# A change to a kernel

A Trainium2 kernel in raw Bass. Each change is traced through the code before it is run; then its result is given, and at the end why.

## The inputs

From the reference program:

~~~python
D_MODEL = 1024
BATCH = 1
SEQ = 256
DEPTH = 2
CHUNK = 64
N_MIXERS = 2
N_A_LAYERS = (DEPTH + 1) // 2
N_B_LAYERS = DEPTH // 2
EPS = 1e-6
RET_HEADS = 4
RET_QK_DIM = D_MODEL // RET_HEADS
RET_V_DIM = 2 * RET_QK_DIM
RET_V_WIDTH = RET_HEADS * RET_V_DIM
RET_IN_WIDTH = 2 * D_MODEL + 2 * RET_V_WIDTH
ROPE_BASE = 10000.0
SGU_BLOCK = 128
SGU_GROUPS = 8
SGU_FFN = 6 * D_MODEL
SGU_HALF = SGU_FFN // 2
SGU_GROUP_DIM = SGU_HALF // SGU_GROUPS
PEER_HEADS = 8
PEER_NKEYS = 128
PEER_EXPERTS = PEER_NKEYS * PEER_NKEYS
PEER_KEY_DIM = 256
PEER_HALF = PEER_KEY_DIM // 2
PEER_TOPK = 16
PEER_TOKEN_BLOCK = 128
DEPTH_2 = 1
MEM_LEN = 256
ATT_WIDTH = D_MODEL // 2
HEAD_DIM = 64
N_ATT_HEADS = ATT_WIDTH // HEAD_DIM
CONV_WIDTH = D_MODEL - ATT_WIDTH
CONV_K = 3
DILATED_PATTERNS = ((128, 1), (512, 4), (2048, 16))
N_MEM_HEADS = 4
MEM_HEAD_DIM = D_MODEL // N_MEM_HEADS
D_FF = 4 * D_MODEL
NORM_EPS = 1e-6
NEG_INF = -1e30
IN_COLS = 3 * ATT_WIDTH + 3 * CONV_WIDTH
def setup_inputs(seed=0):
    out = dict(first_inputs(seed))
    for name, value in second_inputs(seed + 1).items():
        if name != "x":
            out[name + "_2"] = value
    return out
def setup_inputs(seed=0):
    import zlib
    import numpy as np
    out = dict(_drawn_inputs(seed))
    spreads = {}
    factors = {'sgu_b_in': 4.619,
     'sgu_ln_g': 4.043,
     'sgu_ln_b': 7.774,
     'g_mix_2': 3.757,
     'g_attn_out_2': 8.0,
     'g_conv_out_2': 8.0,
     'g_xattn_2': 8.0,
     'g_mem_2': 8.0,
     'g_mlp_2': 4.993,
     'g_final_2': 2.736}
    for name, (base, spread) in spreads.items():
        noise = np.random.default_rng([zlib.crc32(name.encode()), seed]).standard_normal(out[name].shape)
        drawn = base * np.exp(spread * noise) if base else spread * noise
        out[name] = __import__('jax').numpy.asarray(drawn.astype(out[name].dtype))
    for name, factor in factors.items():
        out[name] = (out[name] * factor).astype(out[name].dtype)
    return out
~~~

## The kernel

This version passes the check below. Parts that the changes do not touch are left out, as marked.

~~~python
import collections
from contextlib import ExitStack
import numpy as np
import concourse.bass as bass
from concourse import mybir
F32 = mybir.dt.float32
F32R = mybir.dt.float32r
BF16 = mybir.dt.bfloat16
I32 = mybir.dt.int32
U32 = mybir.dt.uint32
ALU = mybir.AluOpType
ACT = mybir.ActivationFunctionType
AX_X = mybir.AxisListType.X
P = 128
D = 1024
S = 256
TT = S // P
KD = D // P
# ... lines 19 to 33 left out
HD = 64
# ... lines 35 to 40 left out
BK = 4
ROW_SLOTS = 8
DOTS = 16
DIAGS = 4
STEPS = 16
# ... lines 46 to 76 left out
def pick_slots():
    opened = 2 * [{0: (0, 1, 2, 3, 4, 6, 7), OPEN_AT: (5,)}]
    at, before, held = [], [], {}
# ... lines 80 to 91 left out
MODS = [(0, 1), (0, 0), (1, 0), (1, 1), (0, 2), (0, 3), (0, 4), (0, 5), (1, 2), (1, 3), (1, 4), (1, 5)]
# ... lines 93 to 96 left out
def ada_places():
    place, before, held = [], [], {}
# ... lines 99 to 141 left out
def two_blocks(nc, w, out):
    MATS = matrices(w)
    blocks, first_block_of = [], {}
# ... lines 145 to 149 left out
    SUM = sums_in_order()
# ... lines 151 to 166 left out
    with ExitStack() as ctx:
        def sb(name, shape, dt=F32):
            return ctx.enter_context(nc.sbuf_tensor(name, shape, dt))
        def sem(name):
            return ctx.enter_context(nc.semaphore(name))
# ... lines 172 to 199 left out
        hT_high, hT_low = at("hT_high", 0, KD, S, dt=F32R), at("hT_low", 2048, KD, S, dt=F32R)
        hT = (hT_high, hT_low)
        first_rows = [at(f"first{k}", (8192 + 2048 * k) if k < 7 else 2048, 2, D) for k in range(KD)]
# ... lines 203 to 205 left out
        r_qT, r_kT = at("r_qT", 4096, KD, S), at("r_kT", 6144, KD, S)
# ... lines 207 to 212 left out
        p_s, p_qT, p_keysT = at("p_s", 4096, TT, 2048), at("p_qT", 18432, 2, 4, S), at("p_keysT", 20480, 16, P)
# ... lines 214 to 235 left out
        m_kT = nc.alloc_sbuf_tensor_at("m_kT", [P, KD, S], F32, offset=mod_base + 8192)[:]
# ... lines 237 to 242 left out
        b_mT = (at("b_m_high", 12296, KD, S, dt=F32R), at("b_m_low", 14344, KD, S, dt=F32R))
# ... lines 244 to 246 left out
        n_qT, n_p, n_pT = at("n_qT", 6144, KD, S), at("n_p", 8192, 2, TT, S), at("n_pT", 9216, 2, TT, S)
        n_oT = (at("n_o_high", 10240, KD, S, dt=F32R), at("n_o_low", 12288, KD, S, dt=F32R))
        f_a = (at("f_a_high", 4096, 32, S, dt=F32R), at("f_a_low", 12288, 32, S, dt=F32R))
        f_t, f_out = at("f_t", 20480, 2, 4, S), at("f_out", 20480, TT, D)
        part, ss_last = ms, hp[1][:, 0:TT]
        final_gain, mix_gain, x_gain, f_gain, out_gain = gain[:, 0, :], mod[:, 1, 1, :], gain[:, 1, :], gain[:, 0, :], gain[:, 1, :]
        pair = [ctx.enter_context(nc.psum_tensor(f"pair{i}", [P, 2, 512], F32)) for i in range(3)]
        small = [ctx.enter_context(nc.psum_tensor(f"small{i}", [P, 512], F32)) for i in range(2)]
        w_in = [sem(f"w_in{i}") for i in range(R)]
        w_high, w_low = sem("w_high"), sem("w_low")
        t_high = sem("t_high")
        w_used = sem("w_used")
        sum_ready = sem("sum_ready")
        sum_taken = [sem(f"sum_taken{i}") for i in range(3)]
        small_ready = sem("small_ready")
        small_taken = [sem(f"small_taken{i}") for i in range(2)]
        x_in, c_in, cst_in, bias_in = sem("x_in"), sem("c_in"), sem("cst_in"), sem("bias_in")
# ... lines 264 to 269 stand in the diff
        first_in = [sem(f"first_in{k}") for k in range(KD)]
        first_bias_in, first_used = sem("first_bias_in"), sem("first_used")
        ada_in = {a: sem(f"ada_in_{a[0]}{a[1]}") for a in ada_rows}
        ada_used, bias_zero = sem("ada_used"), sem("bias_zero")
        mod_gain_in, mod_gain_used = sem("mod_gain_in"), sem("mod_gain_used")
        kv_ready, kv_taken, mem_gain_in = sem("kv_ready"), sem("kv_taken"), sem("mem_gain_in")
        rope_ang, rope_raw, rope_ready = sem("rope_ang"), sem("rope_raw"), sem("rope_ready")
        scores_ready = sem("scores_ready")
        y_sq, y_ms, y_root, yg_ready = sem("y_sq"), sem("y_ms"), sem("y_root"), sem("yg_ready")
        keys_in = sem("keys_in")
# ... lines 280 to 296 left out
            def did(ins, signal=step, value=None):
                if signal is step:
                    count[0] += 1
                    value = count[0]
                ins.then_inc(signal, 1)
                pending[signal.name] = (signal, value)
# ... lines 303 to 307 left out
        def wait_block_free(eng, old):
            if old in ends_sum:
                which, value = ends_sum[old]
                eng.wait_ge(kv_ready if which == "kv" else sum_ready, value)
            else:
                eng.wait_ge(w_used, old + 1 - sum(e <= old for e in ends_sum))
        def block_after(mat, n):
            return min(mat_ends[mat + (n,)][0] + 2, limit - 1)
        def taken_sum(name):
            i = SUM[name]
            return sum_taken[i % 3], i // 3 + 1
        def taken_small(name):
            i = SMALL[name]
            return small_taken[i % 2], i // 2 + 1
        def sum_of(name):
            return pair[SUM[name] % 3]
        def small_of(name):
            return small[SMALL[name] % 2]
        kv_pair = (SUM[("peer", 1, 1)] + 1) % 3
# ... lines 327 to 338 left out
        def load_ada(eng, j):
            (l, part), k, old = MODS[2 + j // KD], j % KD, ADA_BEFORE[j]
            if old is not None:
                eng.wait_ge(ada_used, old + (1 if old % KD == KD - 1 else 2))
            if j == 0:
                eng.wait_ge(first_used, KD)
            if ADA_AT[j] == ("arena", 21504) and j // KD == 9:
# ... lines 346 to 348 left out
            eng.dma_start(ada_rows[ADA_AT[j]], w["ada_w"][l, k * P:(k + 1) * P, part * D:(part + 1) * D]).then_inc(ada_landed[j][0], 16)
        def mod_of(v):
            l, part = MODS[v]
# ... lines 352 to 358 left out
        def wait_mod(eng, v):
            for half in range(2):
                eng.wait_ge(*taken_small(("mod", v, half)))
# ... lines 362 to 380 left out
        def _(pool):
            def load_gain(dst, row, signal):
                pool.dma_start(dst, bc(row.rearrange("(a d) -> a d", a=1), [P, D])).then_inc(signal, 16)
            def gathers(l):
                for s in range(TT * PICKS):
                    if s % TOPK == 0:
                        pool.wait_ge(idx_ready, l * UNITS + s // TOPK + 1)
                    if s == OPEN_AT:
                        pool.wait_ge(small_ready, SMALL[("scores", l, 3, TT - 1)] + 1)
# ... lines 390 to 405 left out
            def convolution():
# ... lines 407 to 419 left out
                pool.wait_ge(*taken_sum(("w_in", 3)))
# ... lines 421 to 425 left out
            def load_gain_and_bias(v):
                l, part = MODS[v]
# ... lines 428 to 432 left out
                if v > 2:
                    pool.wait_ge(ada_used, KD * (v - 3) + 1)
                if v == 8:
                    pool.wait_ge(bias_zero, 3)
                pool.dma_start(bias_row[0:1, :], w["ada_b"][l:l + 1, part * D:(part + 1) * D]).then_inc(bias_in, 16)
# ... lines 438 to 466 left out
        def _(pe):
            def open_sum(name):
                i = SUM[name]
                if i >= 3:
                    pe.wait_ge(sum_taken[i % 3], i // 3)
            def open_small(name):
                i = SMALL[name]
                if i >= 2:
                    pe.wait_ge(small_taken[i % 2], i // 2)
            def split(i):
                pe.wait_ge(w_low, i + 1)
                return ring_high[:, high_at[i]], ring_low[:, i % R]
            def tile_of(lhs, k, t):
                return lhs[:, t, k, :] if len(lhs.shape) == 4 else lhs[:, k, t * P:(t + 1) * P]
            def tile_product(acc, mat, n, step, kb, lhs, t, first, last):
                high, low = split(first_block_of[mat + (n,)] + step)
                for k in range(BK):
                    kk = kb * BK + k
                    a_high, a_low = tile_of(lhs[0], kk, t), tile_of(lhs[1], kk, t)
                    for j, (a, b) in enumerate(((a_high, high), (a_high, low), (a_low, high))):
                        mm = nc.tensor.matmul(acc[:, t, :], a, b[:, k, :], start=(first and k == 0 and j == 0),
                                              stop=(last and k == BK - 1 and j == 2))
                return mm
            def rows_product(name, mat, n, lhs, kt, before=None, apart=0):
# ... lines 491 to 495 left out
                for step in range(len(order) - apart):
                    if before:
                        before(order[step])
                    for t in range(TT):
                        mm = tile(step, t)
                    mm.then_inc(sum_ready if step == end else w_used, 1)
                for t in range(TT if apart else 0):
                    for step in range(len(order) - apart, len(order)):
                        if before and t == 0:
                            before(order[step])
                        mm = tile(step, t)
                        if t == TT - 1:
                            mm.then_inc(sum_ready if step == end else w_used, 1)
                    if t == 0:
                        mm.then_inc(half_ready, 1)
            def columns_product(name, mat, n, rhs, kt=KD, before=None, parts=None, during=None):
                parts = range(kt // BK) if parts is None else parts
                if 0 in parts:
                    open_sum(name)
                acc = sum_of(name)
                for kb in parts:
                    if before:
                        before(kb)
                    i = first_block_of[mat + (n,)] + kb
                    high, low = split(i)
                    for nt in range(4):
                        if during and kb == 0:
                            during(nt)
                        for k in range(BK):
                            kk = kb * BK + k
                            n_tile = slice(nt * P, (nt + 1) * P)
                            for j, (a, b) in enumerate(((high, rhs[0]), (high, rhs[1]), (low, rhs[0]))):
                                mm = nc.tensor.matmul(acc[:, nt // 2, nt % 2 * S:(nt % 2 + 1) * S], a[:, k, n_tile], b[:, kk, :],
                                                      start=(kk == 0 and nt % 2 == 0 and j == 0), stop=(kk == kt - 1 and j == 2),
                                                      skip_group_check=True)
                    mm.then_inc(sum_ready if kb == kt // BK - 1 else w_used, 1)
            def sum_mod(v):
                if v < 2:
                    pe.wait_ge(first_used, KD)
                    rows = first_rows[KD - 1][:, 1 - v, :]
                else:
                    pe.wait_ge(ada_used, (v - 1) * KD)
                    rows = summed(v)
                for half in range(2):
                    name = ("mod", v, half)
                    open_small(name)
                    nc.tensor.matmul(small_of(name)[:, :], ones[:], rows[:, half * 512:(half + 1) * 512],
                                     start=True, stop=True).then_inc(small_ready, 1)
# ... lines 544 to 548 left out
            def turn_group(n, h, t, g):
# ... lines 550 to 552 left out
                for k in range(4):
                    mm = nc.tensor.transpose(small_of(name)[:, k * P:(k + 1) * P],
                                             h[:, t, (4 * g + k) * P:(4 * g + k + 1) * P], ident[:])
                mm.then_inc(small_ready, 1)
            def turn_rows(n, h, tiles=range(TT)):
                for t in tiles:
                    if t == TT - 1:
                        keep_running(("hT", n, t, 0), FILL.get(n, 0))
                    for g in range(2):
                        turn_group(n, h, t, g)
            def first_tile(n, name, mat, c, step):
                if step == 0:
                    open_sum(name)
                    for g in range(2):
                        pe.wait_ge(*taken_small(("hT", n, 0, g)))
                tile_product(sum_of(name), mat, c, step, step, hT, 0, step == 0, step == 1)
            def second_tile(n, name, mat, c):
                for step in range(2):
                    pe.wait_ge(*taken_small(("hT", n, 1, step)))
                    tile_product(sum_of(name), mat, c, step, step, hT, 1, step == 0, step == 1).then_inc(sum_ready if step else w_used, 1)
            def turn_late(n, h):
                def do(nt):
                    if nt >= 2:
                        turn_group(n, h, nt - 2, 1)
                return do
            def parts_of_hT(n):
                def wait(kb):
                    for t in range(TT):
                        pe.wait_ge(*taken_small(("hT", n, t, kb)))
                return wait
            def wait_hT(n):
                for t in range(TT):
                    for g in range(2):
                        pe.wait_ge(*taken_small(("hT", n, t, g)))
            def retention():
                for c in range(4):
                    columns_product(("ret_in", c), ("ret_in",), c, hT, before=parts_of_hT(0))
                for c in range(4, 12):
                    if c in (6, 8, 10):
                        sum_mod(c // 2 - 1)
                    rows_product(("ret_in", c), ("ret_in",), c, hT, KD)
                sum_mod(5)
                for h in range(RET_HEADS):
                    name = ("ret_s", h)
                    pe.wait_ge(*taken_sum(("ret_in", h // 2)))
                    pe.wait_ge(*taken_sum(("ret_in", 2 + h // 2)))
                    pe.wait_ge(rope_ready, 4)
                    open_small(name)
                    sc = small_of(name)
                    for jt in range(TT):
                        o = sc[:, 0:S] if jt == 0 else sc[:, S:S + P]
                        for half in range(2):
                            mm = nc.tensor.matmul(o, r_kT[:, 2 * h + half, jt * P:(jt + 1) * P],
                                                  r_qT[:, 2 * h + half, jt * P:S], start=(half == 0), stop=(half == 1))
                    mm.then_inc(small_ready, 1)
                for h in range(RET_HEADS):
                    name = ("ret_y", h)
                    pe.wait_ge(scores_ready, h + 1)
                    pe.wait_ge(*taken_sum(("ret_in", 4 + h)))
                    open_sum(name)
                    acc = sum_of(name)
# ... lines 614 to 616 left out
                    nc.tensor.matmul(acc[:, 1, :], r_sT[:, h, S:S + P], vh[:, 1, :], start=False, stop=True)\
                        .then_inc(sum_ready, 1)
                    if h == RET_HEADS - 2:
                        keep_running(("ygT", 0), 5)
                def turn_head(h):
                    pe.wait_ge(yg_ready, h + 1)
                    for b in (2 * h, 2 * h + 1):
                        name = ("ygT", b)
                        open_small(name)
                        for q in range(4):
                            t, f = q % 2, 2 * b + q // 2
                            mm = nc.tensor.transpose(small_of(name)[:, q * P:(q + 1) * P], r_g[:, t, f * P:(f + 1) * P], ident[:])
                        mm.then_inc(small_ready, 1)
                def next_head(kb):
                    if kb + 1 < RET_HEADS:
                        turn_head(kb + 1)
                    for b in (2 * kb, 2 * kb + 1):
                        pe.wait_ge(*taken_small(("ygT", b)))
                turn_head(0)
                rows_product(("ret_out", 0), ("ret_out",), 0, r_ygT, 16, next_head)
                rows_product(("ret_out", 1), ("ret_out",), 1, r_ygT, 16, lambda kb: sum_mod(6 + kb // 2) if kb % 2 == 0 else None, apart=2)
# ... lines 638 to 643 stand in the diff
                    for t in range(TT):
                        name = ("scores", l, c, t)
                        open_small(name)
                        for q in range(4):
# ... lines 648 to 655 stand in the diff
                    if s in (2, 10, 18, 26):
                        part = (2, 10, 18, 26).index(s)
                        c = 2 + part // 2
                        columns_product(("query", l, c), ("query", l), c, hT, parts=(part % 2,))
                    if s in (16, 32):
                        scores(1 + s // 16)
                    if l == 1 and s == 36:
                        sum_mod(11)
                        turn_rows(6, m_h)
                    if s == TURN_AT:
# ... lines 666 to 679 left out
                for i in range(UNITS):
                    t, h = divmod(i, PEER_HEADS)
                    name = ("peer", l, t)
                    if h == 0:
                        open_sum(name)
                    acc = sum_of(name)
                    for k in range(h * TOPK, (h + 1) * TOPK):
# ... lines 687 to 691 left out
                        for half in range(2):
                            mm = nc.tensor.matmul(acc[:, half, :], p_diag[:, n % DIAGS, :], v[:, half * 512:(half + 1) * 512],
                                                  start=(k == 0), stop=(k == PICKS - 1))
                        mm.then_inc(uv_used, 1)
                    if h == PEER_HEADS - 1:
                        pe.wait_ge(uv_used, (l * TT + t + 1) * PICKS)
                        pe.sem_inc(sum_ready, 1)
            def memory_block(c, kb):
                if c == 0 and kb == 0:
                    wait_hT(6)
                    last = max(i for i in SUM.values() if i < SUM[("peer", 1, 0)] and i % 3 == kv_pair)
                    pe.wait_ge(sum_taken[kv_pair], last // 3 + 1)
                if c and kb == 0:
                    pe.wait_ge(kv_taken, c)
                acc = pair[kv_pair]
                high, low = split(first_block_of[("mem_kv", c)] + kb)
                for k in range(BK):
                    kk = kb * BK + k
                    if c < 2:
                        for nt in range(4):
                            n_tile = slice(nt * P, (nt + 1) * P)
                            for j, (a, b) in enumerate(((high, hT[0]), (high, hT[1]), (low, hT[0]))):
                                mm = nc.tensor.matmul(acc[:, nt // 2, nt % 2 * S:(nt % 2 + 1) * S], a[:, k, n_tile], b[:, kk, :],
                                                      start=(kk == 0 and nt % 2 == 0 and j == 0), stop=(kk == KD - 1 and j == 2),
                                                      skip_group_check=True)
                    else:
                        for t in range(TT):
                            a_high, a_low = tile_of(hT[0], kk, t), tile_of(hT[1], kk, t)
                            for j, (a, b) in enumerate(((a_high, high), (a_high, low), (a_low, high))):
                                mm = nc.tensor.matmul(acc[:, t, :], a, b[:, k, :], start=(kk == 0 and j == 0),
                                                      stop=(kk == KD - 1 and j == 2))
                mm.then_inc(kv_ready if kb == 1 else w_used, 1)
            def sgu():
                turn_rows(2, p_h, (1,))
                second_tile(2, ("sgu_v", 0), ("sgu_v",), 6)
                for c in range(1, 6):
                    rows_product(("sgu_v", c), ("sgu_v",), 6 + c, hT, KD)
                sum_mod(8)
                for c in range(6):
                    if c == 3:
                        sum_mod(9)
                    columns_product(("sgu_u", c), ("sgu_u",), c, hT)
                pe.wait_ge(v_ready, TT)
                pe.wait_ge(ws_zero, 1)
                def mix(b):
                    name = ("mixed", b)
                    open_small(name)
                    for q in range(2):
                        f = 2 * b + q
                        for t in range(TT):
                            mm = nc.tensor.matmul(small_of(name)[:, q * S + t * P:q * S + (t + 1) * P],
                                                  s_v[:, t, f * P:(f + 1) * P], s_wsT[:, f // (CU // GROUPS), :],
                                                  start=True, stop=True)
                    mm.then_inc(small_ready, 1)
                def mix_next(kb):
# ... lines 747 to 749 left out
                    pe.wait_ge(us_done, 2 * kb + 2)
# ... lines 751 to 754 left out
            def softmax_turned(tag, h, blocks_of):
                name = (tag + "T", h)
                open_small(name)
                for q, src in enumerate(blocks_of):
                    mm = nc.tensor.transpose(small_of(name)[:, q * P:(q + 1) * P], src, ident[:])
                mm.then_inc(small_ready, 1)
            def hybrid():
                turn_rows(5, b_h, (1,))
                second_tile(5, ("w_in", 2), ("w_in",), 2)
                def att_scores(h):
# ... lines 765 to 768 left out
                    for t in range(TT):
                        mm = nc.tensor.matmul(acc[:, t, 0:(t + 1) * P], b_qT[lo:lo + HD, h // 2, t * P:(t + 1) * P],
                                              b_kT[lo:lo + HD, h // 2, 0:(t + 1) * P], start=True, stop=True)
                    mm.then_inc(sum_ready, 1)
# ... lines 773 to 775 left out
                def att_out(h):
                    pe.wait_ge(*taken_small(("attT", h)))
# ... lines 778 to 783 left out
                    nc.tensor.matmul(o[:, HD:2 * HD], pT[:, 2 * P:3 * P], vh[:, 1, :], start=False, stop=True)\
                        .then_inc(small_ready, 1)
                columns_product(("w_in", 0), ("w_in",), 0, hT)
                columns_product(("w_in", 1), ("w_in",), 1, hT)
                for c in range(2):
                    pe.wait_ge(*taken_sum(("w_in", c)))
# ... lines 790 to 794 left out
                pe.wait_ge(*taken_sum(("w_in", 2)))
                for h in range(HEADS):
# ... lines 797 to 803 left out
                    if h == CONV_AT:
                        pe.wait_ge(sq_ready, 1)
                        open_small(("conv_sq",))
                        for q in range(4):
                            mm = nc.tensor.matmul(small_of(("conv_sq",))[:, 0:S], ones[:], b_sq[:, q, :], start=(q == 0), stop=(q == 3))
                        mm.then_inc(small_ready, 1)
                def halves(kb):
# ... lines 811 to 813 left out
                    for t in range(TT):
# ... lines 815 to 817 left out
                        for q in range(4):
                            mm = nc.tensor.transpose(small_of(name)[:, q * P:(q + 1) * P], b_att[:, t, q * P:(q + 1) * P], ident[:])
                        mm.then_inc(small_ready, 1)
                    for t in range(TT):
                        pe.wait_ge(*taken_small(("att_rows", t)))
# ... lines 823 to 828 left out
            def memory():
                def scores(h):
                    name = ("matt", h)
                    open_sum(name)
                    acc = sum_of(name)
                    for t in range(TT):
                        for e in range(2):
                            mm = nc.tensor.matmul(acc[:, t, 0:S], n_qT[:, 2 * h + e, t * P:(t + 1) * P],
                                                  m_kT[:, 2 * h + e, :], start=(e == 0), stop=(e == 1))
                    mm.then_inc(sum_ready, 1)
# ... lines 839 to 841 left out
                def attend(h):
                    pe.wait_ge(*taken_small(("mattT", h)))
                    name = ("matto", h)
                    open_small(name)
                    for e in range(2):
                        for m in range(2):
                            mm = nc.tensor.matmul(small_of(name)[:, e * S:(e + 1) * S],
                                                  m_v[:, m, h * S + e * P:h * S + (e + 1) * P], n_pT[:, h % 2, m, :],
                                                  start=(m == 0), stop=(m == 1))
                    mm.then_inc(small_ready, 1)
                def later_heads(kb):
# ... lines 853 to 858 left out
                    for h in (2, 3):
                        pe.wait_ge(*taken_small(("matto", h)))
                columns_product(("q_mem", 0), ("q_mem",), 0, hT, before=parts_of_hT(7), during=turn_late(7, b_h))
                pe.wait_ge(*taken_sum(("q_mem", 0)))
# ... lines 863 to 867 left out
                pe.wait_ge(*taken_sum(("q_mem", 1)))
# ... lines 869 to 872 left out
                for h in range(2):
                    pe.wait_ge(*taken_small(("matto", h)))
# ... lines 875 to 880 left out
            def mlp():
                for c in range(8):
                    columns_product(("up", c), ("up",), c, hT, before=parts_of_hT(8), during=None if c else turn_late(8, b_h))
                for c in range(2):
                    rows_product(("down", c), ("down",), c, f_a, 32, lambda kb: pe.wait_ge(a_low, kb + 1), apart=2 * c)
# ... lines 886 to 898 left out
        def _(dve):
# ... lines 900 to 903 left out
            def lows(upto):
                while split_blocks[0] <= upto:
                    i = split_blocks[0]
                    dve.wait_ge(w_high, i + 1)
                    did(V.tensor_tensor(ring_low[:, i % R], ring[:, i % R], ring_high[:, high_at[i]].bitcast(F32), ALU.subtract),
                        w_low, i + 1)
                    split_blocks[0] += 1
# ... lines 911 to 921 left out
            def adas(count):
                for j in range(ada_done[0], ada_done[0] + count):
# ... lines 924 to 930 left out
                    if k == KD - 1 and v > 2:
                        dve.wait_ge(small_ready, SMALL[("mod", v - 1, 1)] + 1)
# ... lines 933 to 940 left out
            def scale_row(v):
                scaled[0] += 1
                dve.wait_ge(mod_gain_in, 16 * scaled[0])
                for half in range(2):
                    name, part = ("mod", v, half), slice(half * 512, (half + 1) * 512)
                    dve.wait_ge(small_ready, SMALL[name] + 1)
# ... lines 947 to 984 left out
            def wait_tile(name, t):
                if t == 0:
                    dve.wait_ge(half_ready, {("ret_out", 1): 1, ("sgu_out", 1): 2, ("down", 1): 3}[name])
                else:
                    dve.wait_ge(sum_ready, SUM[name] + 1)
# ... lines 990 to 1003 left out
            def product_by_halves(n, name, g, scale):
                dve.wait_ge(sum_ready, SUM[name] + 1)
# ... lines 1006 to 1015 left out
            def add_product(name, c, tmp, gate=None):
                dve.wait_ge(sum_ready, SUM[name] + 1)
# ... lines 1018 to 1027 left out
            def first_modulations():
                dve.wait_ge(c_ready, 1)
                dve.wait_ge(first_bias_in, 16)
                for k in range(KD):
                    rows, before = [first_rows[i].rearrange("p a d -> p (a d)") if i >= 0 else first_bias.rearrange("p a d -> p (a d)") for i in (k, k - 1)]
# ... lines 1033 to 1065 left out
            def rotate(c):
                name = ("ret_in", c)
                dve.wait_ge(sum_ready, SUM[name] + 1)
                acc = sum_of(name)
# ... lines 1070 to 1079 left out
                did(V.tensor_tensor(d[:, :, 1, :], x1, sn, ALU.mult), *taken_sum(name))
# ... lines 1081 to 1084 left out
            def retention():
# ... lines 1086 to 1094 left out
                for h in range(RET_HEADS):
                    name = ("ret_s", h)
                    dve.wait_ge(small_ready, SMALL[name] + 1)
                    did(V.tensor_tensor(r_sT[:, h, :], small_of(name)[:, 0:384], r_decay[:, h, :], ALU.mult),
                        *taken_small(name))
# ... lines 1100 to 1102 left out
                def yg_low(h):
                    for b in (2 * h, 2 * h + 1):
                        name = ("ygT", b)
                        low_of(r_ygT[1][:, 2 * b:2 * b + 2, :].rearrange("p f t -> p (f t)"),
                               r_ygT[0][:, 2 * b:2 * b + 2, :].rearrange("p f t -> p (f t)"), small_of(name)[:, :], name)
                for h in range(RET_HEADS):
# ... lines 1109 to 1113 left out
                    dve.wait_ge(*taken_sum(("ret_in", 8 + h)))
                    name = ("ret_y", h)
                    for t in range(TT):
                        g = r_g[:, t, h * 512:(h + 1) * 512]
                        ins = V.scalar_tensor_tensor(out=g, in0=sum_of(name)[:, t, :], scalar=hs[:, 6 + t:7 + t], in1=g,
                                                     op0=ALU.mult, op1=ALU.mult)
                        did(ins, *(taken_sum(name) if t else (dve_step, None)))
# ... lines 1121 to 1126 left out
                first = first_block_of[("ret_out", 0)]
                lows_and_adas(first + 2, (2, 2, 2, 2))
                wait_mod(dve, MOD[0, 2])
                lows(block_after(("ret_out",), 0))
                add_product(("ret_out", 0), 0, r_tmp[:, :, :], mod[:, 0, 2, :])
                scale_row(MOD[0, 4])
                first_half_scaled(p_h, mod[:, 1, 1, :])
                lows(block_after(("ret_out",), 1))
                last_product_and_norm(1, ("ret_out", 1), r_tmp, mod[:, 0, 2, :], p_h, mod[:, 1, 1, :], mod[:, 1, 0, :], MOD[0, 3])
            def choose(l, i, step):
                t, h = divmod(i, PEER_HEADS)
                unit = l * UNITS + i
                sq = [P, TOPK, TOPK]
                cand = p_cand.rearrange("p a b -> p (a b)")
                rows = [p_s[:, t, h * 256 + p * P:h * 256 + (p + 1) * P] for p in range(2)]
# ... lines 1142 to 1148 stand in the diff
                    for p in range(2):
                        chose(V.max_index(p_pos[:, p, 0:8], p_top[:, p, 0:8], rows[p]))
                elif step == 2:
                    for p in range(2):
                        chose(V.match_replace(p_row[:, p, :], p_top[:, p, 0:8], rows[p], LOWEST))
                elif step == 3:
                    for p in range(2):
                        chose(V.max(p_top[:, p, 8:16], p_row[:, p, :]))
                elif step == 4:
                    for p in range(2):
# ... lines 1159 to 1192 left out
                    chose_before()
                    chose(V.tensor_tensor(p_idx[:, h * TOPK:(h + 1) * TOPK], p_ef, p_i[:, 1, :], ALU.add), idx_ready, unit + 1)
            def dot(l, s):
                dve.wait_ge(*landed[l, s])
                n = l * TT * PICKS + s
                u = uv_rows[SLOT[l][s]][:, 0, :]
                V.tensor_tensor_reduce(out=u, in0=u, in1=p_h[:, s // PICKS, :], scale=1.0, scalar=0.0, op0=ALU.mult, op1=ALU.add,
                                       accum_out=p_dot[:, n % DOTS:n % DOTS + 1]).then_inc(dot_ready, 1)
            def peer(l):
# ... lines 1202 to 1213 stand in the diff
                    if l == 0 and i == WS_UNIT - 1:
                        dve.wait_ge(ws_in, 16)
                        did(V.memset(s_wsT[CHUNK:P, :, 0:CHUNK], 0.0), ws_zero, 1)
                    for k in range(TOPK):
                        dot(l, i * TOPK + k)
                        late = LEAD + 2
                        if i == 0 and k < STEPS // 2:
                            choose(l, 1, 2 * k)
                            choose(l, 1, 2 * k + 1)
                        if 0 < i < UNITS - 1 and k < late:
                            choose(l, i + 1, k + LEAD)
                        if i + 2 < UNITS and k >= late:
                            choose(l, i + 2, k - late)
                        s = i * TOPK + k
                        if s in (3, 9, 17):
                            lows(first + 5 + (3, 9, 17).index(s))
                        if s == 40:
                            if l == 1:
                                lows_hT(6)
                            lows(first + 9)
                        if k == late and l == 1 and KV_UNIT <= i < KV_UNIT + 8:
                            lows(kv_first + i - KV_UNIT + 2)
# ... lines 1236 to 1258 left out
            def final_rows_of(t):
                one = slice(t, t + 1)
# ... lines 1261 to 1268 left out
            def end_exit(l, t):
# ... lines 1270 to 1273 left out
                one = slice(t, t + 1)
# ... lines 1275 to 1281 left out
            def add_experts(l, t):
                name = ("peer", l, t)
                dve.wait_ge(sum_ready, SUM[name] + 1)
                did(V.tensor_tensor(p_tmp.rearrange("p (a b) -> p a b", b=512), sum_of(name)[:, :, :],
                                    mod[:, 1, 2, :].rearrange("p (a b) -> p a b", b=512), ALU.mult), *taken_sum(name))
# ... lines 1287 to 1289 left out
            def us_low(b):
                high = s_us[0][:, 2 * b:2 * b + 2, :].rearrange("p f (t i) -> p t f i", i=P)
                us = s_t[:, 4 + 2 * (b % 2):6 + 2 * (b % 2), :].rearrange("p f (t i) -> p t f i", i=P)
                low_of(s_us[1][:, :, 2 * b:2 * b + 2, :], high, us, signal=(us_done, b + 1))
            def sgu():
# ... lines 1295 to 1300 left out
                for c in range(6):
                    name = ("sgu_v", c)
                    lows_and_adas(first_block_of[("sgu_v", 6 + c)] + 2, (1, 1))
                    dve.wait_ge(sum_ready, SUM[name] + 1)
# ... lines 1305 to 1331 left out
                for b in range(CU // 2):
# ... lines 1333 to 1335 left out
                    dve.wait_ge(small_ready, SMALL[name] + 1)
# ... lines 1337 to 1343 left out
                    if b % 2 == 0:
                        dve.wait_ge(*taken_sum(("sgu_u", b // 2)))
# ... lines 1346 to 1361 left out
            def hybrid():
                def att_max(h):
                    name = ("att", h)
                    dve.wait_ge(sum_ready, SUM[name] + 1)
# ... lines 1366 to 1383 left out
                def att_step(h):
# ... lines 1385 to 1387 left out
                    dve.wait_ge(small_ready, SMALL[name] + 1)
# ... lines 1389 to 1405 left out
                dve.wait_ge(sum_ready, SUM[name] + 1)
                dve.wait_ge(*taken_sum(("w_in", 4)))
# ... lines 1408 to 1415 left out
                dve.wait_ge(small_ready, SMALL[name] + 1)
# ... lines 1417 to 1455 left out
            def memory():
# ... lines 1457 to 1464 left out
                def head_max(h):
                    name, hm = ("matt", h), hp[h % 2]
                    dve.wait_ge(sum_ready, SUM[name] + 1)
# ... lines 1468 to 1470 left out
                def head_probs(h):
                    name, hm = ("matt", h), hp[h % 2]
                    dve.wait_ge(e_ready, 2 * (HEADS + h + 1))
                    dve.sem_inc(taken_sum(name)[0], 1)
# ... lines 1475 to 1501 left out
            def mlp():
# ... lines 1503 to 1520 left out
                dve.wait_ge(sum_ready, SUM[("down", 0)] + 1)
# ... lines 1522 to 1553 left out
        def _(act):
            did, settle = own(act, act_step)
            A = nc.scalar
            split_blocks = [0]
            def highs(upto):
                while split_blocks[0] <= upto:
                    i = split_blocks[0]
                    if high_before[i] is not None:
                        wait_block_free(act, high_before[i])
                    act.wait_ge(w_in[i % R], 16 * (i // R + 1))
                    did(A.activation(ring_high[:, high_at[i]], ring[:, i % R], ACT.Copy), w_high, i + 1)
                    split_blocks[0] += 1
# ... lines 1566 to 1600 left out
            def final_tile_square(t):
                one = slice(t, t + 1)
                act.wait_ge(final_rows, t + 1)
                did(A.activation(junk[:], b_h[:, t, :], ACT.Square, accum_out=ss_last[:, one]), final_sq, t + 1)
            def final_tile_root(t):
                one = slice(t, t + 1)
                root_table()
                act.wait_ge(final_ms, t + 1)
                did(A.activation(root[:, one], ms[:, one], ACT.Sqrt, scale=1.0 / D, bias=eps[:, 0:1]), final_root, t + 1)
            def take_hT(n, groups=ALL):
                for t, g in groups:
                    name = ("hT", n, t, g)
                    act.wait_ge(small_ready, SMALL[name] + 1)
                    high_of(hT_high[:, 4 * g:4 * g + 4, t * P:(t + 1) * P],
                            small_of(name)[:, :].rearrange("p (k t) -> p k t", t=P))
            def take_small(name, dst, src):
                act.wait_ge(small_ready, SMALL[name] + 1)
                did(A.activation(dst, src, ACT.Copy), *taken_small(name))
            def take_sum(name, dst, func=ACT.Copy):
                act.wait_ge(sum_ready, SUM[name] + 1)
                did(A.activation(dst, sum_of(name)[:, :, :], func), *taken_sum(name))
            def columns(t):
                return t.rearrange("p (a b) t -> p a (b t)", b=2)
            def take_mod(v):
                for half in range(2):
                    name = ("mod", v, half)
                    take_small(name, mod_of(v)[:, half * 512:(half + 1) * 512], small_of(name)[:, :])
            def retention():
                for c in range(4):
                    highs(block_after(("ret_in",), c))
                    if c == 0:
                        act.wait_ge(rope_ang, 1)
                        did(A.activation(r_sin, r_ang, ACT.Sin), rope_raw, 1)
                        did(A.activation(r_cos, r_ang, ACT.Sin, scale=0.5), rope_raw, 2)
                        act.dma_start(r_decay, w["decay"].rearrange("h p i -> p h i")).then_inc(decay_in, 16)
                for c in range(4):
                    highs(block_after(("ret_in",), 4 + c))
# ... lines 1638 to 1641 left out
                for c in range(4):
                    highs(block_after(("ret_in",), 8 + c))
# ... lines 1644 to 1647 left out
                def yg_high(h):
                    for b in (2 * h, 2 * h + 1):
                        act.wait_ge(small_ready, SMALL[("ygT", b)] + 1)
                        high_of(r_ygT[0][:, 2 * b:2 * b + 2, :].rearrange("p f t -> p (f t)"), small_of(("ygT", b))[:, :])
                for h in range(RET_HEADS):
                    act.wait_ge(sum_ready, SUM[("ret_y", h)] + 1)
                    if h:
                        act.wait_ge(y_ms, h)
                    for t in range(TT):
                        did(A.activation(junk[:, 0:512], sum_of(("ret_y", h))[:, t, :], ACT.Square, accum_out=hs[:, t:t + 1]),
# ... lines 1658 to 1662 left out
                    did(A.activation(hs[:, 4:6], hs[:, 2:4], ACT.Sqrt), y_root, h + 1)
# ... lines 1664 to 1666 left out
                highs(block_after(("ret_out",), 0))
                first_half_root(1)
                highs(block_after(("ret_out",), 1))
                take_mod(7)
                load_keys(0)
                for t in range(TT):
                    last_half_root(1, t)
            def load_keys(l):
                act.dma_start(p_keysT, w["keys_turned"][l]).then_inc(keys_in, 16)
            def peer(l):
                n = 1 + 2 * l
                take_hT(n)
                def exponentials(i):
                    act.wait_ge(best_ready, l * UNITS + i + 1)
# ... lines 1681 to 1699 stand in the diff
                for i in range(UNITS):
                    if l == 1 and i in (5, 7, 9, 11):
                        c = (i - KV_UNIT) // 2 - 1
                        act.wait_ge(kv_ready, c + 1)
                        dst = columns(m_kT[:, 4 * c:4 * c + 4, :]) if c < 2 else m_v[:, :, (c - 2) * 512:(c - 1) * 512]
                        did(A.activation(dst, pair[kv_pair][:, :, :], ACT.Copy), kv_taken, c + 1)
                    if l == 1 and KV_UNIT <= i < KV_UNIT + 8:
                        highs(kv_first + i - KV_UNIT + 2)
                    for k in range(TOPK):
# ... lines 1709 to 1712 left out
                        did(A.activation(p_act[:, d:d + 1], p_dot[:, d:d + 1], ACT.Gelu_apprx_tanh))
                        settle()
                        did(A.activation(p_w[:, d:d + 1], p_act[:, d:d + 1], ACT.Copy, scale=p_gate[:, s % PICKS:s % PICKS + 1]))
# ... lines 1716 to 1718 left out
                        did(A.activation(p_diag[:, n % DIAGS, :], ident[:], ACT.Copy, scale=p_w[:, d:d + 1]), diag_ready, n + 1)
                        if k == (6 if i == 0 else 4) and i + 1 < UNITS:
                            exponentials(i + 1)
                        if s in (6, 14):
                            highs(first + 6 + s // 14)
                        if s in (13, 29):
                            take_query(2 + s // 29)
                        if s in (18, 34):
                            take_scores(2 + s // 34)
                        if s == 38:
# ... lines 1729 to 1731 left out
                            highs(first + 9)
# ... lines 1733 to 1746 left out
            def sgu():
                for c in range(6):
                    highs(block_after(("sgu_v",), 6 + c))
                    act.wait_ge(v_raw, c + 1)
                    vc = s_v[:, :, c * BN:(c + 1) * BN]
                    did(A.activation(vc, vc, ACT.Gelu_apprx_tanh), v_gelu, c + 1)
                take_mod(8)
                for c in range(6):
                    name = ("sgu_u", c)
                    highs(block_after(("sgu_u",), c))
                    if c == 3:
                        take_mod(9)
                    act.wait_ge(sum_ready, SUM[name] + 1)
                    if c == 3:
                        act.wait_ge(v_gained, TT)
                    for q in range(4):
                        f = 4 * c + q
                        did(A.activation(s_u[:, f, :], sum_of(name)[:, q // 2, q % 2 * S:(q % 2 + 1) * S], ACT.Gelu_apprx_tanh,
                                         bias=col[:, 8 + f:9 + f]), *((act_step, None) if q < 3 else taken_sum(name)))
                    settle()
                    if c == 0:
                        act.wait_ge(v_ms, 1)
                        did(A.activation(root[:], ms[:], ACT.Sqrt), v_root, 1)
                for b in range(CU // 2):
                    act.wait_ge(us_ready, b + 1)
                    high_of(s_us[0][:, 2 * b:2 * b + 2, :], s_t[:, 4 + 2 * (b % 2):6 + 2 * (b % 2), :])
                    if b >= 2 and b % 2 == 0:
                        highs(first_block_of[("sgu_out", 0)] + b // 2 + 1)
                highs(block_after(("sgu_out",), 0))
                highs(first_block_of[("sgu_out", 1)] + 5)
# ... lines 1777 to 1781 left out
            def hybrid():
                def exponentials(h):
                    act.wait_ge(smax_ready, h + 1)
                    for t, (a, b) in enumerate(((0, P), (P, 384))):
                        sm = b_sm[:, h % 2, a:b]
                        did(A.activation(sm, sm, ACT.Exp, bias=hp[h % 2][:, 2 + t:3 + t], scale=HD ** -0.5), e_ready, 2 * h + t + 1)
# ... lines 1788 to 1809 left out
                for t in range(TT):
                    act.wait_ge(small_ready, SMALL[("att_rows", t)] + 1)
# ... lines 1812 to 1814 left out
            def memory():
# ... lines 1816 to 1818 left out
                def exponentials(h):
                    act.wait_ge(smax_ready, HEADS + h + 1)
                    if h >= 2:
                        act.wait_ge(*taken_small(("mattT", h - 2)))
                    for t in range(TT):
                        did(A.activation(n_p[:, h % 2, t, :], sum_of(("matt", h))[:, t, 0:S], ACT.Exp, bias=hp[h % 2][:, 2 + t:3 + t],
                                         scale=rstd[:, t:t + 1], accum_out=hp[h % 2][:, 4 + t:5 + t]), e_ready, 2 * (HEADS + h) + t + 1)
                def turned_and_out(h):
                    for g in (h, h + 1):
                        take_small(("mattT", g), n_pT[:, g % 2, :, :].rearrange("p m t -> p (m t)"), small_of(("mattT", g))[:, :])
                    for g in (h, h + 1):
                        act.wait_ge(small_ready, SMALL[("matto", g)] + 1)
# ... lines 1831 to 1844 left out
            def mlp():
                take_hT(8, ((0, 1), (1, 1)))
                for c in range(8):
# ... lines 1848 to 1854 left out
                    act.wait_ge(sum_ready, SUM[name] + 1)
# ... lines 1856 to 1933 left out
~~~

## The check

Each version is built for the chip and then run in the instruction-level simulator with its race detector on. The run must end, and the outputs must be finite and agree with the reference within bounds. A version can fail by a data race, a semaphore race, a deadlock, NaN or inf, wrong values, a read of memory that it has not written, or a refusal by the build. The simulator fills memory that was never written with NaN and refuses most reads of bytes that still belong to an earlier tile. The race detector takes semaphore waits and drains, with what follows from them, as order. Queue order serves between TensorE's matmuls and transposes, except in the row-tile case below; on another engine it does not order a compute instruction's write after an earlier compute instruction's read, whatever the distance. It also counts as data races, when nothing orders them, two engines on one PSUM bank and 32-partition quadrant, reads included; two matmuls from different row tiles of one tiling mode into one bank and quadrant; and two Pool instructions in which different Q7 cores both read or both write the same 16 partitions, the cores being counted from each operand's start partition. A wait on an engine's compute instruction covers its earlier compute instructions. Most reads of SBUF or PSUM bytes last written under another tensor's name are refused, padding included.

## Change 1, to the kernel above

~~~diff
--- before.py
+++ after.py
@@ -264,6 +264,7 @@
         rope_in, decay_in = sem("rope_in"), sem("decay_in")
         gain_in = [sem("gain_in0"), sem("gain_in1")]
         mix_gain_in, half_ready, x_half = sem("mix_gain_in"), sem("half_ready"), sem("x_half")
+        head_ready, head_taken = sem("head_ready"), sem("head_taken")
         final_rows, final_sq, final_ms, final_root = sem("final_rows"), sem("final_sq"), sem("final_ms"), sem("final_root")
         c_ready, ones_ready = sem("c_ready"), sem("ones_ready")
         x_ready, root_ready, h_ready = sem("x_ready"), sem("root_ready"), sem("h_ready")
@@ -638,6 +639,35 @@
             def peer(l):
                 n = 1 + 2 * l
                 turn_rows(n, p_h)
+                def head_product(l, head):
+                    name, mat = ("query", l, 0), ("query", l)
+                    if head == 0:
+                        open_sum(name)
+                    for kb in range(2):
+                        for t in range(TT):
+                            pe.wait_ge(*taken_small(("hT", n, t, kb)))
+                        high, low = split(first_block_of[mat + (0,)] + kb)
+                        for nt in (2 * head, 2 * head + 1):
+                            for k in range(BK):
+                                kk = kb * BK + k
+                                n_tile = slice(nt * P, (nt + 1) * P)
+                                for j, (a, b) in enumerate(((high, hT[0]), (high, hT[1]), (low, hT[0]))):
+                                    mm = nc.tensor.matmul(sum_of(name)[:, head, nt % 2 * S:(nt % 2 + 1) * S], a[:, k, n_tile], b[:, kk, :],
+                                                          start=(kk == 0 and nt % 2 == 0 and j == 0), stop=(kk == KD - 1 and j == 2),
+                                                          skip_group_check=True)
+                        if head and kb == 0:
+                            mm.then_inc(w_used, 1)
+                    mm.then_inc(sum_ready if head else head_ready, 1)
+                def head_scores(l, head):
+                    pe.wait_ge(keys_in, 16 * (l + 1))
+                    pe.wait_ge(head_taken, l + 1) if head == 0 else pe.wait_ge(*taken_sum(("query", l, 0)))
+                    name = ("scores", l, 0, head)
+                    open_small(name)
+                    for q in range(4):
+                        t, part = divmod(q, 2)
+                        mm = nc.tensor.matmul(small_of(name)[:, q * P:(q + 1) * P], p_qT[:, 0, 2 * head + part, t * P:(t + 1) * P],
+                                              p_keysT[:, 2 * head + part, :], start=True, stop=True)
+                    mm.then_inc(small_ready, 1)
                 def scores(c):
                     pe.wait_ge(keys_in, 16 * (l + 1))
                     pe.wait_ge(*taken_sum(("query", l, c)))
@@ -648,8 +678,10 @@
                             mm = nc.tensor.matmul(small_of(name)[:, q * P:(q + 1) * P], p_qT[:, c % 2, q, t * P:(t + 1) * P],
                                                   p_keysT[:, 4 * c + q, :], start=True, stop=True)
                         mm.then_inc(small_ready, 1)
-                columns_product(("query", l, 0), ("query", l), 0, hT, before=parts_of_hT(n))
-                scores(0)
+                head_product(l, 0)
+                head_scores(l, 0)
+                head_product(l, 1)
+                head_scores(l, 1)
                 columns_product(("query", l, 1), ("query", l), 1, hT)
                 scores(1)
                 def between(s):
@@ -1142,7 +1174,7 @@
                 eqs = [p_eq[:, p, :].rearrange("p (a b) -> p a b", b=TOPK) for p in range(2)]
                 chose_before()
                 if step == 0:
-                    dve.wait_ge(*taken_small(("scores", l, h // 2, t)))
+                    dve.wait_ge(*taken_small(("scores", l, h // 2, t if h > 1 else h)))
                     for p in range(2):
                         chose(V.max(p_top[:, p, 0:8], rows[p]))
                 elif step == 1:
@@ -1202,12 +1234,11 @@
                 n = 1 + 2 * l
                 lows_hT(n)
                 first = query_first[l]
-                lows(first + 2)
+                for step in range(STEPS):
+                    choose(l, 0, step)
+                lows(first + 3)
                 if l == 1:
                     norm(6, m_h, m_h, m_row_gain)
-                lows(first + 3)
-                for step in range(STEPS):
-                    choose(l, 0, step)
                 lows(first + 4)
                 settle()
                 for i in range(UNITS):
@@ -1681,19 +1712,26 @@
                     did(A.activation(p_e, p_d, ACT.Exp), exp_ready, l * UNITS + i + 1)
                 def take_query(c):
                     take_sum(("query", l, c), columns(p_qT[:, c % 2]))
+                def take_head_scores(head):
+                    name = ("scores", l, 0, head)
+                    take_small(name, p_s[:, :, head * S:(head + 1) * S], small_of(name)[:, :].rearrange("p (t k) -> p t k", t=TT))
                 def take_scores(c):
                     for t in range(TT):
                         name = ("scores", l, c, t)
                         take_small(name, p_s[:, t, c * 512:(c + 1) * 512], small_of(name)[:, :])
                 first = query_first[l]
-                highs(first + 2)
+                act.wait_ge(head_ready, l + 1)
+                did(A.activation(p_qT[:, 0, 0:2, :].rearrange("p a t -> p (a t)"), sum_of(("query", l, 0))[:, 0, :], ACT.Copy), head_taken, l + 1)
+                take_head_scores(0)
+                act.wait_ge(sum_ready, SUM[("query", l, 0)] + 1)
+                did(A.activation(p_qT[:, 0, 2:4, :].rearrange("p a t -> p (a t)"), sum_of(("query", l, 0))[:, 1, :], ACT.Copy),
+                    *taken_sum(("query", l, 0)))
+                take_head_scores(1)
+                highs(first + 3)
+                exponentials(0)
                 if l == 1:
                     norm_root(6, m_h)
-                take_query(0)
-                highs(first + 3)
-                take_scores(0)
                 highs(first + 4)
-                exponentials(0)
                 take_query(1)
                 take_scores(1)
                 highs(first + 5)
~~~

### Trace

1. The hunks, in order.
 - Semaphores `head_ready` and `head_taken` are added.
 - On PE, `head_product` and `head_scores` are added. They touch `pair` tile banks 0 and 1, `small`, `p_qT[:, 0]`, `p_keysT`, `w_used`, `sum_ready` and `small_ready`. They replace `columns_product(("query", l, 0)...)` and `scores(0)`.
 - In DVE `choose`, the index of the step 0 wait changes.
 - In DVE `peer`, `lows(first + 2)` goes, the 16 steps of unit 0 move ahead of `lows(first + 3)`, and `norm(6)` follows them.
 - In ACT `peer`, `take_head_scores` and two half copies replace `take_query(0)` and `take_scores(0)`. `highs(first + 2)` merges into `highs(first + 3)` after them, `exponentials(0)` moves up, and `norm_root(6)` follows it.

2. New semaphores. For each l, PE raises `head_ready` once (head 0, after kb = 1), and ACT waits for l + 1: 1, then 2. ACT raises `head_taken` once per l, and PE waits for 1, then 2. The second increments come a whole layer later, after PE and ACT have exchanged further waits, so one producer meets each wait in order.

3. Matmul groups. Head 0 runs nt = 0, 1 into `[:, 0, 0:256]` and `[:, 0, 256:512]`; head 1 runs nt = 2, 3 into the same columns of bank 1.
 - `start` is true at kk = 0, j = 0, nt = 0 or nt = 2, once per bank. By the Trainium skill's PSUM page that clears the written bits of the bank, so the odd nt, whose first matmul has no `start`, overwrites and then accumulates.
 - Does the clear of head 1 hit data of head 0? It is another 2 KiB bank, so no.
 - Trip kb = 1, kk = 4..7, adds to both nt. `stop` falls at kk = 7.

4. PSUM conflict. ACT copies `sum_of(...)[:, 0, :]` after `head_ready`, which rides on the last matmul of head 0. Meanwhile PE stands still (`head_scores(0)` waits for `head_taken`) and only afterwards writes `small` and then bank 1. ACT reads bank 1 after `sum_ready`. No bank is shared at once.

5. Block accounting. Block `first` is read in head 0 and head 1; its `w_used` increment comes at `head and kb == 0`, after the last reader. Block `first + 1` ends with `sum_ready` in head 1. That is one `w_used` and one `sum_ready`, as `columns_product` gave, so `old + 1 - sum(...)` in `wait_block_free` still counts right. A release only comes somewhat later.

6. `p_qT` and `p_s` layout. The old copy put bank a, half b into `p_qT[:, 0, 2a + b]`. The new copy puts bank 0 into 0:2 and bank 1 into 2:4, the same places.
 - `head_scores` makes q = 0..3 into (t, part) = (0,0), (0,1), (1,0), (1,1), with key row `2 * head + part`.
 - `take_head_scores` views 512 columns as t = 2 by k = 256 and writes `p_s[:, :, head*256:(head+1)*256]`. `choose` reads `h * 256 + p * P`. For head 1, part 1, t = 1: source columns 384..511, destination `p_s[:, 1, 384:512]`, as read. The values match.

7. Small slots. The names `("scores", l, 0, 0)` and `(…, 1)` are still opened in that order, so `SMALL` indices hold. `open_small` waits for the entry two before. `scores(1)` t = 0 waits for the entry of head 0 that ACT took. Each name is raised once by `small_ready` and once by taken.

8. The `choose` wait. Unit 0 (t=0,h=0) waits for head 0; unit 1 for head 1; unit 2 (h=2) for `("scores", l, 1, 0)`; unit 8 (t=1,h=0) for head 0, which holds both tiles; unit 9 for head 1; unit 15 for `("scores", l, 3, 1)`. Each read has its writer covered. While DVE reads `p_s[:, 0, 0:256]`, ACT writes columns 256..511 of either row, which are disjoint.

9. Overwrites. `p_qT[:, 0]` is next written by `take_query(2)`, after the `sum_ready` of query 2, and PE issued that after `head_scores(1)`. By the TensorE page matmuls complete in program order. The first writes of `p_qT` and `p_s` now follow `head_ready`. Head 0 itself waits for all four `("hT", n, t, kb)` entries and both low blocks, so the old tenants are covered by the same chain as under `sum_ready`.

10. Can PE get blocks `first` and `first + 1` split? DVE now enters `choose(l, 0, 0)` with no `lows` in `peer` before it, and ACT waits for `head_ready` with no `highs`.
 - For l = 0, both engines ran `block_after(("ret_out",), 1)` before. Two blocks beyond that matrix's end are `first` and `first + 1`, if the end means the last block. `lows(block_after(("ret_out",), 0))` before the wait in `add_product` shows that it reaches at least the matrix's needs. Closed for l = 0 on that reading.
 - For l = 1, norm 3 follows `sgu`. The last printed ACT call is `highs(first_block_of[("sgu_out", 1)] + 5)`, with lines 1777 to 1781 left out, and DVE lines 1346 to 1361 are left out too. If neither goes to `block_after(("sgu_out",), 1)`, this deadlocks. The printed lines do not show that it stops short, and retention ends with such a call on both engines.

11. Cycle between ACT and DVE. ACT: half copies, `highs(first + 3)`, `exponentials(0)`, `norm_root(6)`, `highs(first + 4)`. DVE: 16 choose steps, `lows(first + 3)`, `norm(6)`, `lows(first + 4)`.
 - The steps need the scores of head 0 and the exponentials. `exponentials(0)` needs `best_ready` from the steps. ACT gets past `head_taken`, `sum_ready` and head 1 scores by PE alone, since head 1 needs only blocks already split.
 - `highs(first + 3)` may need blocks of query 0 to be free, and ACT has already waited for its `sum_ready`; a staging slot needs an earlier block to be free too, none later than `first + 1` if there are at least two slots.
 - `norm_root(6)` meets `norm(6)` after `lows(first + 3)`, whose `w_high` is already raised. `highs(first + 4)` may need query 1's first block used, and `lows(first + 3)` has supplied it. No cycle.

12. The moved `norm(6)` at l = 1. Gathers can now start, through `idx_ready`, before `norm(6)` has read `m_row_gain` and `m_h`. Do row slots 0..4, 6, 7 overlay these? The declarations of `uv_rows`, `m_h` and `m_row_gain` are left out. `m_h` already lives beside the gathers until `turn_rows(6, m_h)` at s = 36, so its bytes are apart. `m_row_gain` and the norm's scratch stay open, with no printed conflict.

13. DVE ordering after the move. `settle()` still stands before the unit loop, and each step begins with `chose_before()`. The operands of the ACT copies are fp32 PSUM to SBUF, 512 columns from one bank, which is legal.

14. Weighing. Counts, layout, banks and waits close. The riskiest new access is the copy of bank 0 while PE goes on to bank 1, closed by `head_ready` on the last matmul of head 0 and the bank index `head`. What remains rests on left-out lines: the splits before the peer of l = 1, and the place of `m_row_gain`. The forecast is a pass.

Verdict before the run: it passes the check (chance of passing: 79 in 100).

### Result

The version passed the check. It also gave the right result on a Trainium2 chip.

## Why change 1 passed

A near version deadlocked:

~~~text
DeadlockException: Deadlock detected!
simulate(): machine quiescent with 17 timeline(s) still parked — deadlock:
  core 0 I-11229: parked on SemWait { wait: SyncWait { sync_type: semaphore, id: 104, ant_name: Some("w_high"), wait_mode: sem_ge_imm, wait_value: Some(35), wait_reg: None }, receive_overhead_ns: 7 }
  core 0 I-15370: parked on SemWait { wait: SyncWait { sync_type: semaphore, id: 107, ant_name: Some("w_used"), wait_mode: sem_ge_imm, wait_value: Some(19), wait_reg: None }, receive_overhead_ns: 4 }
[cut]
~~~

From that version to this one:

~~~diff
--- before.py
+++ after.py
@@ -1235,5 +1235,4 @@
                 lows_hT(n)
                 first = query_first[l]
-                lows(first + 2)
                 for step in range(STEPS):
                     choose(l, 0, step)
@@ -1722,5 +1721,4 @@
                         take_small(name, p_s[:, t, c * 512:(c + 1) * 512], small_of(name)[:, :])
                 first = query_first[l]
-                highs(first + 2)
                 act.wait_ge(head_ready, l + 1)
                 did(A.activation(p_qT[:, 0, 0:2, :].rearrange("p a t -> p (a t)"), sum_of(("query", l, 0))[:, 0, :], ACT.Copy), head_taken, l + 1)
~~~

The easiest place to break was the split of the query blocks on ACT. Block `first` is now read by both heads, and its `w_used` increment comes only at `if head and kb == 0`. That point lies behind `head_scores(l, 0)`, whose wait on `head_taken` only ACT's first half copy can meet.

The near version put `highs(first + 2)` before that copy. For l = 0, `ret_in` takes 12 × 2 blocks and `ret_out` 2 × 4, so `first` is 32 and `first + 2` is 34. If block 34 reuses the space of block 32, `wait_block_free` asks for 32 + 1 − 14 = 19, the value in `w_used` ... `wait_value: Some(19)`. ACT waited for head 1, head 1 for `head_taken`, and `head_taken` for ACT. The other printed wait, `w_high` 35, is likely DVE's `lows(first + 2)` for block 34, stuck behind ACT.

This version runs `highs(first + 3)` after both half copies and `take_head_scores(1)`. ACT has by then waited for `sum_ready` of query 0, which PE raises after that `w_used`. The rule comes from the code: a release wait must not stand ahead of the signal its release needs. The message confirms it.

Removing DVE's `lows(first + 2)` alone would not break the cycle, while removing ACT's call alone likely would (both not run).

The trace in hindsight. The forecast was right. Step 11 decided it: "ACT has already waited for its `sum_ready`" closes the release of blocks `first` and `first + 1`. Step 5 noticed the later release but did not follow it to `head_taken`.

Step 14 is false where it names "the copy of bank 0 while PE goes on to bank 1". PE must pass `pe.wait_ge(head_taken, l + 1)` before head 1, so that copy has finished before bank 1 is written. The riskiest place was the block release.

Step 10 (splits before the peer of l = 1) and step 12 (`m_row_gain` beside the gathers) rested on left-out lines. The pass settles both for the simulator; the right result on the chip is a separate observation.

To carry over. When a product is divided so that its second part waits for a consumer's copy of the first, check that the consumer makes no wait before that copy for a weight block which only the second part releases.
